# A change to a kernel

A Trainium2 kernel in Tile. Each change is traced through the code before it is run; then its result is given, and at the end why.

## The inputs

From the reference program:

~~~python
D_MODEL = 2048
BATCH = 1
SEQ = 256
DEPTH = 1
NSA_HEADS = 8
NSA_KV_GROUPS = 2
NSA_HEAD_DIM = 128
CMP_LEN = 32
CMP_STRIDE = 16
SLC_BLOCK = 64
SLC_TOPK = 8
WINDOW = 512
WIN_QBLOCK = 128
SLC_QBLOCK = 64
SSD_INNER = D_MODEL
SSD_HEAD_DIM = 64
SSD_HEADS = SSD_INNER // SSD_HEAD_DIM
SSD_GROUPS = 4
SSD_STATE = 128
SSD_CONV = 4
SSD_CHUNK = 128
RET_HEADS = 4
RET_QK_DIM = 128
RET_V_DIM = 256
RET_CHUNK = 128
D_FF = -(-8 * D_MODEL // (3 * 256)) * 256
NSA_Q = NSA_HEADS * NSA_HEAD_DIM
NSA_KV = NSA_KV_GROUPS * NSA_HEAD_DIM
SSD_BC = SSD_GROUPS * SSD_STATE
SSD_CONV_DIM = SSD_INNER + 2 * SSD_BC
RET_QK = RET_HEADS * RET_QK_DIM
RET_V = RET_HEADS * RET_V_DIM
IN_SPLITS = (NSA_Q, 6 * NSA_KV, 3 * NSA_HEADS, SSD_INNER, SSD_CONV_DIM, SSD_HEADS, 2 * RET_QK, RET_V, RET_V, 3 * D_MODEL)
D_IN = sum(IN_SPLITS)
NEG_INF = -1e30
FORCE_SCORE = 1e9
EPS = 1e-6
kernel_name = 'hybrid_nsa_ssd_retention_block'
_first_inputs = setup_inputs
_narrow_inputs = setup_inputs
~~~

## The kernel

This version passes the check below. Parts that the changes do not touch are left out, as marked.

~~~python
import math
from collections import deque
from contextlib import ExitStack
import numpy as np
import concourse.bass as bass
import concourse.tile as tile
from concourse import mybir
F32 = mybir.dt.float32
F32R = mybir.dt.float32r
AF = mybir.ActivationFunctionType
OP = mybir.AluOpType
AX = mybir.AxisListType
PSUM = bass.MemoryType.PSUM
DRAM = bass.MemoryType.DRAM
P = 128
D = 2048
S = 256
NT = 2
KD = D // P
D_FF = 5632
KF = D_FF // P
EPS = 1e-6
NEG = -1e32
O_Q, O_KV, O_Z, O_X, O_B, O_C = 0, 1024, 2584, 4632, 6680, 7192
O_RQ, O_RV, O_RG, O_MG = 7736, 8760, 9784, 10808
NSA_SLOPES = [2.0 ** -(i + 1) for i in range(8)]
NCMP = 15
NC2 = 32
CMP_LEN, CMP_STRIDE = 32, 16
def _constants():
    f = np.float32
    i = np.arange(P)
    parts = {}
    parts["ident"] = np.eye(P, dtype=f)
    tri = (i[:, None] <= i[None, :]).astype(f)
    parts["tri"] = tri
    H, Lc = 4, P
    log_g = np.log1p(-np.exp2(-5.0 - np.arange(H, dtype=np.float64)))
    diff = (i[:, None] - i[None, :]).astype(np.float64)
    dmat = np.where(diff >= 0, np.exp(np.maximum(diff, 0.0) * log_g[:, None, None]), 0.0)
    sc = P ** -0.5
    parts["dmat"] = (dmat.transpose(2, 0, 1) * sc).reshape(P, H * P).astype(f)
    q_dec = np.exp((i + 1.0)[None, :] * log_g[:, None]) * sc
    parts["qdec"] = np.broadcast_to(q_dec.reshape(1, H * P), (P, H * P)).astype(f)
    parts["kdec"] = np.exp((Lc - 1.0 - i)[:, None] * log_g[None, :]).astype(f)
    d1 = (P + i[:, None] - np.arange(2 * P)[None, :]).astype(np.float64)
    parts["dist"] = np.where(d1 >= 0, -d1, NEG).astype(f)
    pos = np.arange(S).reshape(NT, P)
    end = np.arange(NCMP) * CMP_STRIDE + CMP_LEN - 1
    dc = (pos[:, :, None] - end[None, None, :]).astype(np.float64)
    parts["dcmp"] = np.where(dc >= 0, -dc, NEG).transpose(1, 0, 2).reshape(P, NT * NCMP).astype(f)
    parts["anyc"] = (dc >= 0).any(-1).T.astype(f)
    late = ("dmat", "qdec", "kdec")
    off, packed = {}, []
    for names in ([n for n in parts if n not in late], late):
        o = 0
        for n in names:
            off[n] = (o, o + parts[n].shape[1])
            o += parts[n].shape[1]
        packed.append(np.ascontiguousarray(np.concatenate([parts[n] for n in names], axis=1)))
    return packed[0], packed[1], off
_CST, _CSTR, _COFF = _constants()
_POFF = {}
def _params(i):
    def cols(a, n):
        return np.asarray(a).reshape(n, P).T
    parts = {
        "nmix": cols(i["norm_mix"], 16),
        "nffn": cols(i["norm_ffn"], 16),
        "ssdn": cols(i["ssd_norm"], 16),
        "retn": cols(i["ret_norm"], 8),
        "convw": np.asarray(i["conv_w"])[0].reshape(4, 24, P).transpose(2, 0, 1).reshape(P, 96),
        "convb": cols(i["conv_b"], 24),
        "kpe": np.asarray(i["cmp_k_pe"])[0].T,
        "vpe": np.asarray(i["cmp_v_pe"])[0].T,
        "dtb": np.broadcast_to(np.asarray(i["dt_bias"]), (P, 32)),
        "alog": np.broadcast_to(np.asarray(i["a_log"]), (P, 32)),
        "dskip": np.broadcast_to(np.asarray(i["d_skip"]), (P, 32)),
    }
    o = 0
    for n, a in parts.items():
        _POFF[n] = (o, o + a.shape[1])
        o += a.shape[1]
    return np.ascontiguousarray(np.concatenate(list(parts.values()), axis=1))
def _build(tc, a):
    nc = tc.nc
    ctx = ExitStack()
    w_in = a["w_in"]
    def pool(name, bufs=1, side=None, space=None, waits="tile"):
        kw = {}
        if space is not None:
            kw["space"] = space
        if side is not None:
            kw["side"] = side
        if space is not DRAM:
            kw["reuse_waits"] = waits
        es = ExitStack()
        p = es.enter_context(tc.tile_pool(name=name, bufs=bufs, **kw))
        return p, es
    cp, _c = pool("const", side="right")
    ctx.enter_context(_c)
    rawp, _c = pool("raw", 4, side="right")
    ctx.enter_context(_c)
    hlp, _c = pool("hl", 4)
# ... lines 105 to 113 left out
    def act(out, in_, func, **kw):
        nc.scalar.activation(out, in_, func, **kw)
    V = nc.vector
    def aux(name="ax"):
        return xp.tile([P, 512], F32, tag="ax", name=name)
    cst = cp.tile([P, _CST.shape[1]], F32, name="cst")
    prm = cp.tile([P, a["prm"].shape[1]], F32, name="prm")
    with tc.high_priority(offset=100000):
        nc.scalar.dma_start(prm, a["prm"])
    def C(n, of=None):
        lo, hi = _COFF[n]
        return (cst if of is None else of)[:, lo:hi]
    def R(n):
        lo, hi = _POFF[n]
        return prm[:, lo:hi]
    ident = C("ident")
    tri = C("tri")
    mhalf = cp.tile([P, 8], F32, name="mhalf")
    nc.gpsimd.memset(mhalf, -0.5)
    hconv = cp.tile([P, 120], F32, name="hconv")
    def transpose(out, in_):
        n = in_.shape[0]
        nc.tensor.transpose(out, in_, ident[:n, :n])
    def rsqrt(out, in_, scale, eps):
        n = out.shape[1]
        nc.gpsimd.tensor_scalar(out, in_, scale, eps, OP.mult, OP.add)
        nc.gpsimd.tensor_tensor(out, out, mhalf[:, :n], OP.pow)
    urgent, steady, slow = deque(), deque(), deque()
    def pump():
        for q in (urgent, steady, slow):
            if q:
                try:
                    next(q[0])
                except StopIteration:
                    q.popleft()
                return
    def drain(*queues):
        for q in queues:
            while q:
                for _ in q.popleft():
                    pass
    def pause(n):
        for _ in range(n):
            yield
    def stream(xh, xl, K, w, c0, n, evac, tail=0, before=None, fine=False):
        ps = [mp.tile([P, 512], F32, tag="mp", name=f"mp{t}") for t in range(NT)]
        cnt = 0
        held = []
        for kq in range(0, K, 2):
            if before is not None:
                before(kq)
            parts = lambda kq: [slice(0, 1), slice(1, 2)] if fine and kq == 0 else [slice(0, 2)]
            raw = rawp.tile([P, 2, 512], F32, tag="raw", name="raw")
            src = w[kq * P:(kq + 2) * P, c0:c0 + n].rearrange("(k p) c -> p k c", p=P)
            wh = hlp.tile([P, 2, 512], F32R, tag="wh", name="wh")
            wl = hlp.tile([P, 2, 512], F32R, tag="wl", name="wl")
            with tc.high_priority(offset=3000):
                for ks in parts(kq):
                    nc.sync.dma_start(raw[:, ks, :n], src[:, ks, :])
                    act(wh[:, ks, :n], raw[:, ks, :n], AF.Copy)
                    V.tensor_tensor(wl[:, ks, :n], raw[:, ks, :n], wh[:, ks, :n], OP.subtract)
            if kq == K - 4:
                drain(urgent)
            held += [(kq + kk, kk, t, wh, wl) for kk in range(2) for t in range(NT)]
            if kq >= K - 2 * tail and kq < K - 2:
                continue
            if tail and kq == K - 2:
                held.sort(key=lambda e: (e[2], e[0]))
            for k, kk, t, h, l in held:
                ts = slice(t * P, (t + 1) * P)
                o = ps[t][:, :n]
                for i, (xx, ww) in enumerate(((xh, h), (xh, l), (xl, h))):
                    mm = nc.tensor.matmul(o, xx[:, k, ts], ww[:, kk, :n], start=(k == 0 and i == 0),
                                          stop=(k == K - 1 and i == 2))
                    if tail and k >= K - 2 * tail:
                        tc.keep_in_program_order(mm)
                    cnt += 1
                    if cnt % 3 == 0:
                        pump()
                if tail and k == K - 1 and t < NT - 1:
                    evac(t, ps[t][:, :n])
            held = []
        drain(urgent, steady)
        for t in range(NT - 1 if tail else 0, NT):
            evac(t, ps[t][:, :n])
    def to_features(src, c0, scale, s0, dh, dl, k0):
        for b in range(0, 4, 2):
            ps = aux("tf")
# ... lines 202 to 212 left out
    def exchange(pl, src, queue, tag="tq", bufs=1):
        tq = pl.tile([P, 4, 8, 32], F32, tag=tag, name="tq", bufs=bufs)
        st = pl.tile([P, 4, 8, 32], F32, tag="xs", name="st_x", bufs=1)
        for t in range(NT):
            V.transpose(tq.rearrange("p b (f t) q -> p t f b q", t=NT)[:, t], src[:, t, :].rearrange("p (f b q) -> p f b q", f=4, b=4))
        for x in range(4):
            for b in range(4):
                queue.dma_start(st[32 * b:32 * b + 32, x], tq[32 * x:32 * x + 32, b])
        return st
    def quarters(d, k, n):
        return d[:, k:k + n, :].rearrange("p f (t a q) -> p a (f t) q", t=NT, a=4)
    def task_exchange(pl, src, dh, dl, k0, scale=None, gap=24, **kw):
        st = exchange(pl, src, nc.gpsimd, **kw)
        yield from pause(gap)
        oh, ol = quarters(dh, k0, 4), quarters(dl, k0, 4)
        if scale is not None:
            for f in range(4):
                v = st.rearrange("p a (f t) q -> p f a (t q)", f=4)[:, f]
                V.tensor_scalar(v, v, scale[:, f:f + 1], None, OP.mult)
        act(oh, st, AF.Copy)
        V.tensor_tensor(ol, st, oh, OP.subtract)
    uh = ap_.tile([P, KD, S], F32R, tag="ah", name="uh")
    ul = ap_.tile([P, KD, S], F32R, tag="al", name="ul")
    xt_pool, xt_es = pool("xt", side="right")
    xT = xt_pool.tile([P, KD, S], F32, name="xT")
    xsq = xt_pool.tile([P, 2, S], F32, name="xsq")
    xTr = a["xT"].rearrange("(k p) t -> p k t", p=P)
    ones = cp.tile([P, 1], F32, name="ones")
    nc.gpsimd.memset(ones, 1.0)
    idle = xt_pool.tile([P, 384], F32, name="idle")
    V.memset(idle, 0.0)
    warm = cp.tile([P, 1], F32, name="warm")
    def load_x(k, queue):
        queue.dma_start(xT[:, k, :], xTr[:, k, :])
    def use_x(k):
        sv = R("nmix")[:, k:k + 1]
        act(uh[:, k, :], xT[:, k, :], AF.Copy, scale=sv)
        V.scalar_tensor_tensor(ul[:, k, :], xT[:, k, :], sv, uh[:, k, :], OP.mult, OP.subtract)
    def square_x(k):
        if k < 2:
            act(xsq[:, k, :], xT[:, k, :], AF.Square)
        else:
            act(xT[:, k, :], xT[:, k, :], AF.Square)
            V.tensor_tensor(xsq[:, k % 2, :], xsq[:, k % 2, :], xT[:, k, :], OP.add)
    rstd = cp.tile([P, 2], F32, name="rstd")
    hrstd = cp.tile([P, 2], F32, name="hrstd")
    def row_norm(ps):
        for t in range(NT):
            for i in range(2):
                nc.tensor.matmul(ps[:, t:t + 1], xsq[:, i, t * P:(t + 1) * P], ones, start=(i == 0), stop=(i == 1))
        ssq = cp.tile([P, 2], F32, name="ssq")
        V.tensor_copy(ssq, ps[:, 0:2])
        rsqrt(rstd, ssq, 1.0 / D, EPS)
        V.tensor_scalar(hrstd, rstd, 0.5, None, OP.mult)
        V.tensor_scalar(hconv[:, 0:96], R("convw"), 0.5, None, OP.mult)
        V.tensor_scalar(hconv[:, 96:120], R("convb"), 0.5, None, OP.mult)
    def proj(c0, n, evac, **kw):
        stream(uh, ul, KD, w_in, c0, n, evac, **kw)
    nyp, ny_es = pool("nsay")
    bp, b_es = pool("bigT")
    ysh = bp.tile([P, KD, S], F32R, tag="bh", name="ysh")
    ysl = bp.tile([P, KD, S], F32R, tag="bl", name="ysl")
    np1, np1_es = pool("nsa1")
    def evac_to(get, scale=None):
        box = []
        def f(t, ps):
            if not box:
                box.append(get())
            n = ps.shape[1]
            act(box[0][:, t, :n], ps, AF.Copy, scale=(rstd if scale is None else scale)[:, t:t + 1])
        f.box = box
        return f
    def conv_pair(src, c0, ch, dst):
        ps = aux("cv")
        for b in range(2):
            for t in range(NT):
                transpose(ps[:, b * S + t * P: b * S + (t + 1) * P],
                          src[:, t, c0 + b * P: c0 + (b + 1) * P])
                yield
        for b in range(2):
            c = ch + b
            pv = ps[:, b * S:(b + 1) * S]
            d = dst[:, b, :]
            act(d, pv, AF.Identity, scale=hconv[:, 72 + c:73 + c], bias=hconv[:, 96 + c:97 + c])
            for j in range(1, 4):
                wj = hconv[:, (3 - j) * 24 + c:(3 - j) * 24 + c + 1]
                V.scalar_tensor_tensor(d[:, j:], pv[:, :S - j], wj, d[:, j:], OP.mult, OP.add)
        th = sp_.tile([P, 2, S], F32, tag="th", name="th", bufs=2)
        act(th, dst, AF.Tanh)
        V.scalar_tensor_tensor(dst, th, 1.0, dst, OP.add, OP.mult)
    HN = 1056
    hpieces = ((0, 512), (512, 256), (768, 288))
    hps = [[(mp if c == 0 else xp).tile([P, 512], F32, tag="mp" if c == 0 else "ax", name="hp") for _ in range(NT)]
           for c in range(3)]
    with tc.high_priority(offset=90000):
# ... lines 308 to 313 left out
    for k in range(KD):
        raw = xt_pool.tile([P, HN], F32, tag="hraw", name="hraw", bufs=5)
        wh = xt_pool.tile([P, HN], F32R, tag="hwh", name="hwh", bufs=3)
        wl = xt_pool.tile([P, HN], F32R, tag="hwl", name="hwl", bufs=3)
        with tc.high_priority(offset=3000):
# ... lines 319 to 333 left out
        for c, (c0, n) in enumerate(hpieces):
# ... lines 335 to 345 left out
    bt = sp_.tile([P, NT, 512], F32, tag="t4a", name="bt")
    ct = sp_.tile([P, NT, 544], F32, tag="t4b", name="ct")
# ... lines 348 to 350 left out
        c0, n = hpieces[c]
        for t in range(NT):
            act(ct[:, t, c0 - 512:c0 - 512 + n], hps[c][t][:, 0:n], AF.Copy, scale=rstd[:, t:t + 1])
    bc = sp_.tile([P, 8, S], F32, name="bc")
    btok = sp_.tile([P, 4, P], F32, name="btok")
    sm = sp_.tile([P, 10, 64], F32, name="sm")
    def task_b():
        yield from pause(4)
        for c in range(0, 4, 2):
            yield from conv_pair(bt, c * P, 16 + c, bc[:, c:c + 2, :])
        yield from pause(10)
        ps = aux("bk")
        for g in range(4):
            transpose(ps[:, g * P:(g + 1) * P], bc[:, g, 0:P])
            yield
        act(btok, ps.rearrange("p (g n) -> p g n", g=4), AF.Copy)
    steady.append(task_b())
    steady.append(conv_pair(ct, 0, 20, bc[:, 4:6, :]))
    def s64(i):
        return sm[:, i, :]
    def s3(i):
        return sm[:, i, :].rearrange("p (t h) -> p t h", t=NT)
# ... lines 373 to 375 left out
    adram = dp.tile([32, NT, P], F32, name="adram")
    def task_dt():
# ... lines 378 to 393 left out
        ps = aux("acum")
# ... lines 395 to 400 left out
        act_t = sp_.tile([32, NT, P], F32, name="act_t")
# ... lines 402 to 406 left out
    def h8(v):
        return v.rearrange("p (h q) -> p h q", h=8)
    def b64(v):
        return v.unsqueeze(2).broadcast_to([P, 8, 64])
    erows, ys, zs = {}, {}, {}
    def task_decay(g):
        hs = slice(8 * g, 8 * g + 8)
        erow = erows[g] = sp_.tile([P, 8, NT, P], F32, tag="e8", name="erow", bufs=2)
# ... lines 415 to 417 left out
        ps = aux("cb")
# ... lines 419 to 422 left out
        cbm = sp_.tile([P, NT, P], F32, tag="cbm", name="cbm")
# ... lines 424 to 442 left out
    def task_x(g, xg):
        hs = slice(8 * g, 8 * g + 8)
        erow = erows[g]
        xc = sp_.tile([P, 4, S], F32, tag="xc", name="xc")
# ... lines 447 to 449 left out
        xdt = sp_.tile([P, NT, 512], F32, tag="xdt", name="xdt")
        y = ys[g] = sp_.tile([P, NT, 512], F32, tag="y", name="y")
        xw = sp_.tile([P, 512], F32, tag="xw", name="xw")
# ... lines 453 to 462 left out
        ps = aux("st")
        nc.tensor.matmul(ps, btok[:, g, :], xw, start=True, stop=True)
        yield
        prev = sp_.tile([P, 512], F32, tag="prev", name="prev")
# ... lines 467 to 474 left out
        ps = aux("yo")
        nc.tensor.matmul(ps, bc[:, 4 + g, P:S], prev, start=True, stop=True)
        yield
        yo = sp_.tile([P, 512], F32, tag="prev", name="yo")
        V.tensor_tensor(h8(yo), h8(ps), b64(eac[:, hs]), OP.mult)
        V.tensor_tensor(y[:, 1, :], y[:, 1, :], yo, OP.add)
    def task_z(g, zg):
        y = ys[g]
        sq = sp_.tile([P, 4], F32, tag="sq", name="sq")
        for t in range(NT):
            th = sp_.tile([P, 512], F32, tag="th", name="thz", bufs=2)
            act(th, zg[:, t, :], AF.Tanh)
            V.scalar_tensor_tensor(zg[:, t, :], th, 1.0, zg[:, t, :], OP.add, OP.mult)
            V.tensor_tensor(y[:, t, :], y[:, t, :], zg[:, t, :], OP.mult)
            act(zg[:, t, :], y[:, t, :], AF.Square, accum_out=sq[:, t:t + 1])
        rsqrt(sq[:, 2:4], sq[:, 0:2], 1.0 / 512, EPS)
        for t in range(NT):
            V.tensor_scalar(y[:, t, :], y[:, t, :], sq[:, 2 + t:3 + t], None, OP.mult)
        yield from task_exchange(sp_, y, ysh, ysl, 4 * g, R("ssdn")[:, 4 * g:4 * g + 4])
    for g in range(4):
        steady.append(task_decay(g))
        ev = evac_to(lambda: sp_.tile([P, NT, 512], F32, tag="t4a", name="xg"))
        proj(O_X + 512 * g, 512, ev)
        steady.append(task_x(g, ev.box[0]))
        ev = evac_to(lambda: sp_.tile([P, NT, 512], F32, tag="t4b", name="zg"), hrstd)
        proj(O_Z + 512 * g, 512, ev)
        steady.append(task_z(g, ev.box[0]))
    n4 = lambda nm: (lambda: np1.tile([P, NT, 512], F32, tag="n4", name=nm, bufs=2))
# ... lines 503 to 505 left out
    s_es.close()
    mpool, m_es = pool("merge", side="right")
    merged = mpool.tile([P, NT, D], F32, name="merged")
    ynh = nyp.tile([P, 8, S], F32R, name="ynh")
    ynl = nyp.tile([P, 8, S], F32R, name="ynl")
    gp, g_es = pool("mgate", side="right")
    np2, np2_es = pool("nsa2", side="right")
    kTh = np2.tile([P, 2, 2, S], F32R, name="kTh")
    kTl = np2.tile([P, 2, 2, S], F32R, name="kTl")
    vth = np2.tile([P, NT, 2, S], F32R, name="vth")
    vtl = np2.tile([P, NT, 2, S], F32R, name="vtl")
    gates = np2.tile([P, NT, 24], F32, name="gates")
    blk = {}
    for b in range(2):
        blk[b] = np2.tile([P, CMP_LEN, NC2], F32, tag="bp", name=f"blk{b}", bufs=2)
    kch = np2.tile([P, NC2], F32R, name="kch")
    kcl = np2.tile([P, NC2], F32R, name="kcl")
    vch = np2.tile([NCMP, 2, P], F32R, name="vch")
    vcl = np2.tile([NCMP, 2, P], F32R, name="vcl")
    def split(dh, dl, src):
        act(dh, src, AF.Copy)
        V.tensor_tensor(dl, src, dh, OP.subtract)
    def mm3(out, lh, ll, rh, rl, start=True, stop=True):
        nc.tensor.matmul(out, lh, rh, start=start, stop=False)
        yield
        nc.tensor.matmul(out, lh, rl, start=False, stop=False)
        yield
        nc.tensor.matmul(out, ll, rh, start=False, stop=stop)
        yield
    def task_blocks():
        yield from pause(3)
        for b, nm in ((0, "kpe"), (1, "vpe")):
            nc.gpsimd.memset(blk[b].rearrange("p l (g n) -> p l g n", g=2)[:, :, :, NCMP:16], 0.0)
            ps = aux("kc")
            for g in range(2):
                for t in range(NT):
                    transpose(ps[:, g * S + t * P:g * S + (t + 1) * P],
                              kc[:, t, b * S + g * P:b * S + (g + 1) * P])
                    yield
            for g in range(2):
                pv = ps[:, g * S:(g + 1) * S]
                win = bass.AP(tensor=pv.tensor, offset=pv.offset,
                              ap=[list(pv.ap[0]), [1, CMP_LEN], [CMP_STRIDE, NCMP]])
                V.tensor_tensor(blk[b][:, :, g * 16:g * 16 + NCMP], win,
                                R(nm).unsqueeze(2).broadcast_to([P, CMP_LEN, NCMP]), OP.add)
    def task_compress():
        for b, nm in ((0, "k"), (1, "v")):
            w1 = a[f"cmp_{nm}_w1"].rearrange("(l d) e -> d l e", d=P)
            w2 = np2.tile([P, P], F32, tag="w2", name="w2", bufs=2)
            nc.gpsimd.dma_start(w2, a[f"cmp_{nm}_w2"])
            ps = aux("c1")
            for q in range(4):
                wq = np2.tile([P, 8, P], F32, tag="w1", name="wq", bufs=2)
                nc.gpsimd.dma_start(wq, w1[:, 8 * q:8 * q + 8, :])
                for l in range(8):
                    nc.tensor.matmul(ps[:, 0:NC2], wq[:, l, :], blk[b][:, 8 * q + l, :],
                                     start=(q == 0 and l == 0), stop=(q == 3 and l == 7))
                    yield
            u = np2.tile([P, 4, NC2], F32, tag="gelu", name="u")
            act(u[:, 0, :], ps[:, 0:NC2], AF.Copy)
            V.tensor_tensor(u[:, 1, :], u[:, 0, :], u[:, 0, :], OP.mult)
            V.tensor_scalar(u[:, 1, :], u[:, 1, :], 0.044715, 1.0, OP.mult, OP.add)
            V.tensor_tensor(u[:, 1, :], u[:, 1, :], u[:, 0, :], OP.mult)
            act(u[:, 2, :], u[:, 1, :], AF.Tanh, scale=math.sqrt(2.0 / math.pi))
            V.tensor_scalar(u[:, 2, :], u[:, 2, :], 1.0, 0.5, OP.add, OP.mult)
            V.tensor_tensor(u[:, 3, :], u[:, 2, :], u[:, 0, :], OP.mult)
            yield from pause(8)
            ps = aux("c2")
            if b == 0:
                nc.tensor.matmul(ps[:, 0:NC2], w2, u[:, 3, :], start=True, stop=True)
                yield
                split(kch, kcl, ps[:, 0:NC2])
            else:
                for g in range(2):
                    nc.tensor.matmul(ps[0:NCMP, g * P:(g + 1) * P], u[:, 3, g * 16:g * 16 + NCMP], w2,
                                     start=True, stop=True)
                    yield
                split(vch, vcl, ps[0:NCMP, 0:S].rearrange("p (g d) -> p g d", g=2))
    def task_keys(src, sl):
        yield from pause(3)
        ps = aux("kt")
        for g in range(2):
            for t in range(NT):
                transpose(ps[:, g * S + t * P:g * S + (t + 1) * P], src[:, t, g * P:(g + 1) * P])
                yield
        split(kTh[:, :, sl, :], kTl[:, :, sl, :], ps.rearrange("p (g k) -> p g k", g=2))
    steady.append(task_blocks())
    box = {}
    def evac_v(t, b, ps):
        act(vth[:, t, b, :], ps, AF.Copy, scale=rstd[:, t:t + 1])
        V.scalar_tensor_tensor(vtl[:, t, b, :], ps, rstd[:, t:t + 1], vth[:, t, b, :], OP.mult, OP.subtract)
    def evac_ks(t, ps):
        if t == 0:
            box["ks"] = n4("ks")()
        act(box["ks"][:, t, 0:S], ps[:, 0:S], AF.Copy, scale=rstd[:, t:t + 1])
        evac_v(t, 0, ps[:, S:2 * S])
    proj(O_KV + 512, 512, evac_ks)
# ... lines 603 to 607 left out
    def evac_vw(t, ps):
        evac_v(t, 1, ps[:, 0:S])
        act(gates[:, t, :], ps[:, S:S + 24], AF.Tanh, scale=hrstd[:, t:t + 1])
        V.tensor_scalar(gates[:, t, :], gates[:, t, :], 1.0, 0.5, OP.add, OP.mult)
    proj(O_KV + 1280, 280, evac_vw)
    qT = {}
    def task_q(g, q):
        qT[g] = [np2.tile([P, 4, S], F32R, tag=n, name=n) for n in ("qTh", "qTl")]
        yield from pause(3)
        for jp in range(2):
            ps = aux("qt")
            for j in range(2):
                for t in range(NT):
                    transpose(ps[:, j * S + t * P:j * S + (t + 1) * P],
                              q[:, t, (2 * jp + j) * P:(2 * jp + j + 1) * P])
                    yield
            pv = ps.rearrange("p (j q) -> p j q", j=2)
            js = slice(2 * jp, 2 * jp + 2)
            act(qT[g][0][:, js, :], pv, AF.Copy, scale=P ** -0.5)
            V.scalar_tensor_tensor(qT[g][1][:, js, :], pv, P ** -0.5, qT[g][0][:, js, :], OP.mult, OP.subtract)
    def task_attend(g, t):
        nk = (t + 1) * P
        qs = slice(t * P, (t + 1) * P)
        gt = gates[:, t, 12 * g:12 * g + 12].rearrange("p (j b) -> p j b", j=4)
        st = np2.tile([P, 4, 12], F32, tag="st", name="st", bufs=2)
        mx, sm_, fa = st[:, :, 0:3], st[:, :, 3:6], st[:, :, 6:9]
        pc = np2.tile([P, 4, 16], F32, tag="pc", name="pc", bufs=2)
        pcv = pc[:, :, 0:NCMP]
        psc = aux("sc")
        for j in range(4):
            yield from mm3(psc[:, j * 16:(j + 1) * 16], qT[g][0][:, j, qs], qT[g][1][:, j, qs],
                           kch[:, g * 16:(g + 1) * 16], kcl[:, g * 16:(g + 1) * 16])
        pts = []
        for j in range(4):
            h = 4 * g + j
            V.scalar_tensor_tensor(pc[:, j, 0:NCMP], C("dcmp")[:, t * NCMP:(t + 1) * NCMP], NSA_SLOPES[h],
                                   psc[:, j * 16:j * 16 + NCMP], OP.mult, OP.add)
            if j % 2 == 0:
                pt = np2.tile([P, 2, 2, S], F32, tag="w1", name="pt", bufs=2)
                pts.append(pt)
            ps = aux("ss")
            yield from mm3(ps[:, 0:2 * nk], qT[g][0][:, j, qs], qT[g][1][:, j, qs],
                           kTh[:, g, :, 0:nk], kTl[:, g, :, 0:nk])
            dist = C("dist")[:, S - nk:S]
            V.scalar_tensor_tensor(pt[:, j % 2, :, 0:nk], dist.unsqueeze(1).broadcast_to([P, 2, nk]), NSA_SLOPES[h],
                                   ps[:, 0:2 * nk].rearrange("p (b k) -> p b k", b=2), OP.mult, OP.add)
        V.tensor_reduce(mx[:, :, 0], pcv, AX.X, OP.max, negate=True)
        for i in range(2):
            V.tensor_reduce(mx[:, 2 * i:2 * i + 2, 1:3], pts[i][:, :, :, 0:nk], AX.X, OP.max, negate=True)
        for j in range(4):
            act(pc[:, j, 0:NCMP], pc[:, j, 0:NCMP], AF.Exp, bias=mx[:, j, 0:1], accum_out=sm_[:, j, 0:1])
            for b in range(2):
                v = pts[j // 2][:, j % 2, b, 0:nk]
                act(v, v, AF.Exp, bias=mx[:, j, b + 1:b + 2], accum_out=sm_[:, j, b + 1:b + 2])
        V.reciprocal(fa, sm_)
        V.tensor_tensor(fa, fa, gt, OP.mult)
        V.tensor_scalar(fa[:, :, 0], fa[:, :, 0], C("anyc")[:, t:t + 1], None, OP.mult)
        V.tensor_tensor(pcv, pcv, fa[:, :, 0].unsqueeze(2).broadcast_to([P, 4, NCMP]), OP.mult)
        for i in range(2):
            v = pts[i][:, :, :, 0:nk]
            V.tensor_tensor(v, v, fa[:, 2 * i:2 * i + 2, 1:3].unsqueeze(3).broadcast_to([P, 2, 2, nk]), OP.mult)
        yield from pause(24)
        yps = aux("ny")
        ps = aux("pcT")
        for j in range(4):
            transpose(ps[0:NCMP, j * P:(j + 1) * P], pc[:, j, 0:NCMP])
            yield
        pT = np2.tile([P, 2, 512], F32R, tag="bp", name="pcT", bufs=2)
        split(pT[0:NCMP, 0, :], pT[0:NCMP, 1, :], ps[0:NCMP, :])
        todo = [(vch[:, g, :], vcl[:, g, :], pT[0:NCMP, 0, :], pT[0:NCMP, 1, :])]
        for b in range(2):
            for kb in range(t + 1):
                ps = aux("pT")
                for j in range(4):
                    transpose(ps[:, j * P:(j + 1) * P], pts[j // 2][:, j % 2, b, kb * P:(kb + 1) * P])
                    yield
                pT = np2.tile([P, 2, 512], F32R, tag="bp", name="pT", bufs=2)
                split(pT[:, 0, :], pT[:, 1, :], ps)
                yield from mm3(yps, *todo.pop(), start=(b == 0 and kb == 0), stop=False)
                gs = slice(g * P, (g + 1) * P)
                todo.append((vth[:, kb, b, gs], vtl[:, kb, b, gs], pT[:, 0, :], pT[:, 1, :]))
        yield from pause(3)
        yield from mm3(yps, *todo.pop(), start=False, stop=True)
        yv = yps.rearrange("p (j q) -> p j q", j=4)
        split(ynh[:, 4 * g:4 * g + 4, qs], ynl[:, 4 * g:4 * g + 4, qs], yv)
    def nsa_queries(g):
        ev = evac_to(n4("q"))
        proj(O_Q + 512 * g, 512, ev)
        steady.append(task_q(g, ev.box[0]))
        for t in range(NT):
            slow.append(task_attend(g, t))
    nsa_queries(0)
    def merge(b, yh, yl, K, w, after=None, chunks=range(4)):
        for c in chunks:
            cs = slice(c * 512, (c + 1) * 512)
            box = []
            def ev_gate(t, ps):
                if not box:
                    box.append(gp.tile([P, NT, 512], F32, tag="gt", name="gt"))
                act(box[0][:, t, :], ps, AF.Tanh, scale=hrstd[:, t:t + 1])
            proj(O_MG + b * D + c * 512, 512, ev_gate)
            gt = box[0]
            def ev_p(t, ps):
                if b == 1:
                    V.scalar_tensor_tensor(merged[:, t, cs], gt[:, t, :], 1.0, ps, OP.add, OP.mult)
                else:
                    V.scalar_tensor_tensor(gt[:, t, :], gt[:, t, :], 1.0, ps, OP.add, OP.mult)
                    nc.gpsimd.tensor_tensor(merged[:, t, cs], merged[:, t, cs], gt[:, t, :], OP.add)
            stream(yh, yl, K, w, c * 512, 512, ev_p)
            if after is not None:
                after(c)
    merge(1, ysh, ysl, KD, a["p_ssd"], chunks=(0,))
# ... lines 720 to 727 left out
    yrh = ryp.tile([P, 8, S], F32R, name="yrh")
    yrl = ryp.tile([P, 8, S], F32R, name="yrl")
    rp, r_es = pool("ret")
    cstr = rp.tile([P, _CSTR.shape[1]], F32, name="cstr")
    nc.gpsimd.dma_start(cstr, a["cstr"])
    rqT = rp.tile([P, 4, S], F32, name="rqT")
    rkT = rp.tile([P, 4, S], F32, name="rkT")
    qdT = rp.tile([P, 4, P], F32, name="qdT")
    kd = rp.tile([P, 4, P], F32, name="kd")
    rv = rp.tile([P, NT, 1024], F32, name="rv")
    rg = rp.tile([P, NT, 1024], F32, name="rg")
    yy = rp.tile([P, NT, 1024], F32, name="yy")
    rq = rp.tile([P, NT, 512], F32, tag="r4", name="rq", bufs=2)
    rk = rp.tile([P, NT, 512], F32, tag="r4", name="rk", bufs=2)
# ... lines 742 to 758 left out
    def task_ret(heads):
        yield from pause(3)
        for h in heads:
# ... lines 762 to 767 left out
            sT = rp.tile([P, NT, P], F32, tag="sT", name="sT", bufs=2)
# ... lines 769 to 773 left out
            rprev = rp.tile([P, 256], F32, tag="rprev", name="rprev", bufs=2)
# ... lines 775 to 783 left out
            bn = rp.tile([P, NT, 10], F32, tag="bn", name="bn", bufs=2)
# ... lines 785 to 790 left out
    def task_rg(c):
        cs = slice(c * 512, (c + 1) * 512)
        for t in range(NT):
            th = rp.tile([P, 512], F32, tag="rth", name="rth", bufs=2)
            act(th, rg[:, t, cs], AF.Tanh)
            V.scalar_tensor_tensor(rg[:, t, cs], th, 1.0, rg[:, t, cs], OP.add, OP.mult)
            V.tensor_tensor(yy[:, t, cs], yy[:, t, cs], rg[:, t, cs], OP.mult)
        yield from task_exchange(rp, yy[:, :, cs], yrh, yrl, 4 * c, R("retn")[:, 4 * c:4 * c + 4])
# ... lines 799 to 811 left out
    mh = mtp.tile([P, KD, S], F32R, name="mh")
    ml = mtp.tile([P, KD, S], F32R, name="ml")
# ... lines 814 to 830 left out
    fh = ap_.tile([P, KD, S], F32R, tag="ah", name="fh")
    fl = ap_.tile([P, KD, S], F32R, tag="al", name="fl")
    sq2 = cp.tile([P, NT, 4], F32, name="sq2")
    r2 = cp.tile([P, 3, NT], F32, name="r2")
    xres = a["x"].rearrange("(t p) c -> p t c", p=P)
    box = {}
    def open_x2():
        g_es.close()
        m_es.close()
        x2p, box["x2es"] = pool("x2", side="right")
        box["x2"] = x2p.tile([P, NT, D], F32, name="x2")
        for c in range(4):
            nc.gpsimd.dma_start(box["x2"][:, :, c * 512:(c + 1) * 512], xres[:, :, c * 512:(c + 1) * 512])
        box["tmp"], box["tmpes"] = pool("ftmp", side="right")
    def task_f(c):
        if c < 3:
            yield from pause(2)
            yield from task_exchange(box["tmp"], box["x2"][:, :, c * 512:(c + 1) * 512], fh, fl, c * 4,
                                     R("nffn")[:, 4 * c:4 * c + 4], tag="hb", bufs=2)
        else:
            yield from pause(4)
            yield from to_features(box["x2"], c * 512, R("nffn"), c * 4, fh, fl, c * 4)
    for c in range(4):
        cs = slice(c * 512, (c + 1) * 512)
        def ev_o(t, ps):
            if c == 0 and t == 0:
                open_x2()
            x2 = box["x2"]
            V.scalar_tensor_tensor(x2[:, t, cs], ps, 0.5, x2[:, t, cs], OP.mult, OP.add)
            jk = box["tmp"].tile([P, 512], F32, tag="jk", name="jk", bufs=2)
            act(jk, x2[:, t, cs], AF.Square, accum_out=sq2[:, t, c:c + 1])
# ... lines 862 to 872 left out
    hh = hp_.tile([P, KF, S], F32R, name="hh")
    hl = hp_.tile([P, KF, S], F32R, name="hl")
    def task_hidden(hb, i):
        yield from pause(2)
        yield from task_exchange(tmp_p, hb, hh, hl, 4 * i, tag="hb", bufs=2)
    for i in range(11):
        hbox = []
        def ev_g(t, ps):
            if not hbox:
                hbox.append(tmp_p.tile([P, NT, 512], F32, tag="hb", name="hb", bufs=2))
            th = tmp_p.tile([P, 512], F32, tag="jk", name="fth", bufs=2)
            act(th, ps, AF.Tanh, scale=r2[:, 1, t:t + 1])
            V.scalar_tensor_tensor(hbox[0][:, t, :], th, 1.0, ps, OP.add, OP.mult)
        stream(fh, fl, KD, a["w_gate"], i * 512, 512, ev_g)
        hb = hbox[0]
        def ev_u(t, ps):
            V.scalar_tensor_tensor(hb[:, t, :], hb[:, t, :], r2[:, 2, t:t + 1], ps, OP.mult, OP.mult)
        stream(fh, fl, KD, a["w_up"], i * 512, 512, ev_u)
        urgent.append(task_hidden(hb, i))
    nfb = ap_.tile([P, D], F32, tag="ah", name="nfb")
    nc.gpsimd.dma_start(nfb, a["norm_final"].broadcast_to([P, D]))
    sq3 = cp.tile([P, NT, 4], F32, name="sq3")
    r3 = cp.tile([P, NT], F32, name="r3")
    outr = a["out"].rearrange("(t p) c -> p t c", p=P)
    for c in range(4):
        cs = slice(c * 512, (c + 1) * 512)
        def ev_d(t, ps):
            xv, rc = x2[:, t, cs], r3[:, t:t + 1]
            jk = tmp_p.tile([P, 512], F32, tag="jk", name="jk3", bufs=2)
            if c < 3:
# ... lines 903 to 905 left out
                if c == 2:
                    V.tensor_reduce(rc, sq3[:, t, 0:3], AX.X, OP.add)
                    V.tensor_scalar(rc, rc, 1.0 / D, EPS, OP.mult, OP.add)
                return
            with tc.high_priority(offset=6000):
                for i in range(2):
                    hs = slice(i * 256, (i + 1) * 256)
                    V.tensor_tensor(xv[:, hs], xv[:, hs], ps[:, hs], OP.add)
                    act(jk[:, hs], xv[:, hs], AF.Square, accum_out=sq3[:, t, 2 + i:3 + i])
                V.tensor_tensor(sq3[:, t, 2:3], sq3[:, t, 2:3], sq3[:, t, 3:4], OP.add)
                V.scalar_tensor_tensor(rc, sq3[:, t, 2:3], 1.0 / D, rc, OP.mult, OP.add)
                nc.gpsimd.tensor_tensor(rc, rc, mhalf[:, 0:1], OP.pow)
                for q in range(4):
                    qs = slice(q * 512, (q + 1) * 512)
                    if q == 3:
                        V.scalar_tensor_tensor(x2[:, t, qs], x2[:, t, qs], rc, nfb[:, qs], OP.mult, OP.mult)
                    elif q == 1:
                        act(x2[:, t, qs], x2[:, t, qs], AF.Copy, scale=rc)
                    else:
                        V.tensor_scalar(x2[:, t, qs], x2[:, t, qs], rc, None, OP.mult)
                    (nc.scalar if q == 1 else nc.sync).dma_start(outr[:, t, qs], x2[:, t, qs])
        stream(hh, hl, KF, a["w_down"], c * 512, 512, ev_d, tail=3 if c == 3 else 0)
    h_es.close()
    tmp_es.close()
    x2_es.close()
    ctx.close()
def _arrays(i):
    i = {k: np.asarray(v) for k, v in i.items()}
    arr = {"x": i["x"][0], "xT": i["x"][0].T, "prm": _params(i), "cst": _CST, "cstr": _CSTR, "norm_final": i["norm_final"].reshape(1, D)}
    for n in ("w_in", "cmp_k_w1", "cmp_k_w2", "cmp_v_w1", "cmp_v_w2", "p_nsa", "p_ssd", "p_ret",
              "w_out", "w_gate", "w_up", "w_down"):
        arr[n] = i[n][0]
    return {n: np.ascontiguousarray(v) for n, v in arr.items()}
def kernel(**inputs):
    import concourse.bacc as bacc
# ... lines 941 to 943 left out
    for n, v in _arrays(inputs).items():
        arrays[f"in_{n}_dram"] = v
        aps[n] = nc.dram_tensor(f"in_{n}_dram", v.shape, mybir.dt.from_np(v.dtype), kind="ExternalInput").ap()
    aps["out"] = nc.dram_tensor("out_0_dram", (S, D), F32, kind="ExternalOutput").ap()
    with tile.TileContext(nc, schedule_with_timeline_sim=True) as tc:
        _build(tc, aps)
    r = run_bass_kernel_spmd(nc, [arrays], core_ids=[0])
    return np.asarray(r.results[0]["out_0_dram"]).reshape(1, S, D)
~~~

## The check

Each version is built for the chip and then run in the instruction-level simulator with its race detector on. The run must end, and the outputs must be finite and agree with the reference within bounds. A version can fail by a data race, a semaphore race, a deadlock, NaN or inf, wrong values, a read of memory that it has not written, or a refusal by the build. The simulator fills memory that was never written with NaN and refuses most reads of bytes that still belong to an earlier tile. Tile gives a tile its slot at its first write; tiles of one tag take their slots in the order in which the code first writes them, while other ready work may be reordered; a deadlock over slots is found when the kernel is built.

## Change 1, to the kernel above

~~~diff
--- before.py
+++ after.py
@@ -44,22 +44,25 @@
     parts["qdec"] = np.broadcast_to(q_dec.reshape(1, H * P), (P, H * P)).astype(f)
     parts["kdec"] = np.exp((Lc - 1.0 - i)[:, None] * log_g[None, :]).astype(f)
     d1 = (P + i[:, None] - np.arange(2 * P)[None, :]).astype(np.float64)
-    parts["dist"] = np.where(d1 >= 0, -d1, NEG).astype(f)
+    dist = np.where(d1 >= 0, -d1, NEG)
     pos = np.arange(S).reshape(NT, P)
     end = np.arange(NCMP) * CMP_STRIDE + CMP_LEN - 1
     dc = (pos[:, :, None] - end[None, None, :]).astype(np.float64)
-    parts["dcmp"] = np.where(dc >= 0, -dc, NEG).transpose(1, 0, 2).reshape(P, NT * NCMP).astype(f)
+    dcmp = np.concatenate([np.where(dc >= 0, -dc, NEG), np.full((NT, P, 1), NEG)], axis=2)
+    parts["dist0"] = np.concatenate([dist[:, P:], dcmp[0], dist[:, P:]], axis=1).astype(f)
+    parts["dist1"] = np.concatenate([dist[:, P:], dist[:, :P], dcmp[1], dist], axis=1).astype(f)
     parts["anyc"] = (dc >= 0).any(-1).T.astype(f)
     late = ("dmat", "qdec", "kdec")
+    nsa = ("dist0", "dist1", "anyc")
     off, packed = {}, []
-    for names in ([n for n in parts if n not in late], late):
+    for names in ([n for n in parts if n not in late + nsa], late, nsa):
         o = 0
         for n in names:
             off[n] = (o, o + parts[n].shape[1])
             o += parts[n].shape[1]
         packed.append(np.ascontiguousarray(np.concatenate([parts[n] for n in names], axis=1)))
-    return packed[0], packed[1], off
-_CST, _CSTR, _COFF = _constants()
+    return (*packed, off)
+_CST, _CSTR, _CSTN, _COFF = _constants()
 _POFF = {}
 def _params(i):
     def cols(a, n):
@@ -269,6 +272,7 @@
     def proj(c0, n, evac, **kw):
         stream(uh, ul, KD, w_in, c0, n, evac, **kw)
     nyp, ny_es = pool("nsay")
+    cbst = [nyp.tile([P, CMP_LEN // 2, P], F32R, tag=f"yn{i}", name=f"cbst{i}") for i in range(2)]
     bp, b_es = pool("bigT")
     ysh = bp.tile([P, KD, S], F32R, tag="bh", name="ysh")
     ysl = bp.tile([P, KD, S], F32R, tag="bl", name="ysl")
@@ -506,22 +510,26 @@
     s_es.close()
     mpool, m_es = pool("merge", side="right")
     merged = mpool.tile([P, NT, D], F32, name="merged")
-    ynh = nyp.tile([P, 8, S], F32R, name="ynh")
-    ynl = nyp.tile([P, 8, S], F32R, name="ynl")
     gp, g_es = pool("mgate", side="right")
     np2, np2_es = pool("nsa2", side="right")
-    kTh = np2.tile([P, 2, 2, S], F32R, name="kTh")
-    kTl = np2.tile([P, 2, 2, S], F32R, name="kTl")
+    NK = 2 * S + 16
+    kTh = np2.tile([P, 2, NK], F32R, name="kTh")
+    kTl = np2.tile([P, 2, NK], F32R, name="kTl")
     vth = np2.tile([P, NT, 2, S], F32R, name="vth")
     vtl = np2.tile([P, NT, 2, S], F32R, name="vtl")
     gates = np2.tile([P, NT, 24], F32, name="gates")
     blk = {}
     for b in range(2):
         blk[b] = np2.tile([P, CMP_LEN, NC2], F32, tag="bp", name=f"blk{b}", bufs=2)
-    kch = np2.tile([P, NC2], F32R, name="kch")
-    kcl = np2.tile([P, NC2], F32R, name="kcl")
-    vch = np2.tile([NCMP, 2, P], F32R, name="vch")
-    vcl = np2.tile([NCMP, 2, P], F32R, name="vcl")
+    vch = np2.tile([P, 2, P], F32R, name="vch")
+    vcl = np2.tile([P, 2, P], F32R, name="vcl")
+    cstn = np2.tile([P, _CSTN.shape[1]], F32, name="cstn")
+    nc.gpsimd.dma_start(cstn, a["cstn"])
+    pcz = np2.tile([P, 4, P], F32, name="pcz")
+    cscr = np2.tile([P, 2, NK], F32, tag="w1", name="cscr", bufs=2).rearrange("p a b -> p (a b)")
+    hs, w2, uz = (cscr[:, i * S:(i + 1) * S].rearrange("p (b e) -> p b e", b=2) for i in range(3))
+    u = cscr[:, 3 * S:4 * S].rearrange("p (i n) -> p i n", i=4)
+    fold = cscr[:, 4 * S:4 * S + NC2]
     def split(dh, dl, src):
         act(dh, src, AF.Copy)
         V.tensor_tensor(dl, src, dh, OP.subtract)
@@ -548,39 +556,61 @@
                               ap=[list(pv.ap[0]), [1, CMP_LEN], [CMP_STRIDE, NCMP]])
                 V.tensor_tensor(blk[b][:, :, g * 16:g * 16 + NCMP], win,
                                 R(nm).unsqueeze(2).broadcast_to([P, CMP_LEN, NCMP]), OP.add)
+            for i in range(2):
+                v = blk[b][:, 16 * i:16 * i + 16, :]
+                h = cbst[i][:, :, 64 * b:64 * b + NC2]
+                act(h, v, AF.Copy)
+                V.tensor_tensor(cbst[i][:, :, 64 * b + NC2:64 * b + 2 * NC2], v, h, OP.subtract)
+        for z in (uz, pcz):
+            nc.gpsimd.memset(z, 0.0)
+        V.tensor_tensor(fold[0:64, :], ident[0:64, 0:NC2], ident[0:64, NC2:2 * NC2], OP.add)
+        V.tensor_tensor(fold[64:P, :], ident[64:P, 64:64 + NC2], ident[64:P, 64 + NC2:P], OP.add)
     def task_compress():
+        w1 = [a[f"cmp_{nm}_w1"].rearrange("(l d) e -> d l e", d=P) for nm in ("k", "v")]
         for b, nm in ((0, "k"), (1, "v")):
-            w1 = a[f"cmp_{nm}_w1"].rearrange("(l d) e -> d l e", d=P)
-            w2 = np2.tile([P, P], F32, tag="w2", name="w2", bufs=2)
-            nc.gpsimd.dma_start(w2, a[f"cmp_{nm}_w2"])
-            ps = aux("c1")
-            for q in range(4):
-                wq = np2.tile([P, 8, P], F32, tag="w1", name="wq", bufs=2)
-                nc.gpsimd.dma_start(wq, w1[:, 8 * q:8 * q + 8, :])
-                for l in range(8):
-                    nc.tensor.matmul(ps[:, 0:NC2], wq[:, l, :], blk[b][:, 8 * q + l, :],
-                                     start=(q == 0 and l == 0), stop=(q == 3 and l == 7))
+            nc.gpsimd.dma_start(w2[:, b, :], a[f"cmp_{nm}_w2"])
+        ps = aux("c1")
+        for q in range(8):
+            raw = rawp.tile([P, 4, 2, P], F32, tag="raw", name="craw")
+            wh = hlp.tile([P, 4, 2 * P], F32R, tag="wh", name="cwh")
+            wl = hlp.tile([P, 4, 2 * P], F32R, tag="wl", name="cwl")
+            rv_ = raw.rearrange("p l b e -> p l (b e)")
+            with tc.high_priority(offset=2000):
+                for b in range(2):
+                    nc.sync.dma_start(raw[:, :, b, :], w1[b][:, 4 * q:4 * q + 4, :])
+                act(wh, rv_, AF.Copy)
+                V.tensor_tensor(wl, rv_, wh, OP.subtract)
+            yield from pause(5)
+            for l in range(4):
+                for i, ww in enumerate((wh, wl)):
+                    nc.tensor.matmul(ps[:, 0:2 * P], cbst[q // 4][:, (4 * q + l) % 16, :], ww[:, l, :],
+                                     start=(q == 0 and l == 0 and i == 0), stop=(q == 7 and l == 3 and i == 1))
                     yield
-            u = np2.tile([P, 4, NC2], F32, tag="gelu", name="u")
-            act(u[:, 0, :], ps[:, 0:NC2], AF.Copy)
-            V.tensor_tensor(u[:, 1, :], u[:, 0, :], u[:, 0, :], OP.mult)
-            V.tensor_scalar(u[:, 1, :], u[:, 1, :], 0.044715, 1.0, OP.mult, OP.add)
-            V.tensor_tensor(u[:, 1, :], u[:, 1, :], u[:, 0, :], OP.mult)
-            act(u[:, 2, :], u[:, 1, :], AF.Tanh, scale=math.sqrt(2.0 / math.pi))
-            V.tensor_scalar(u[:, 2, :], u[:, 2, :], 1.0, 0.5, OP.add, OP.mult)
-            V.tensor_tensor(u[:, 3, :], u[:, 2, :], u[:, 0, :], OP.mult)
-            yield from pause(8)
-            ps = aux("c2")
-            if b == 0:
-                nc.tensor.matmul(ps[:, 0:NC2], w2, u[:, 3, :], start=True, stop=True)
-                yield
-                split(kch, kcl, ps[:, 0:NC2])
-            else:
-                for g in range(2):
-                    nc.tensor.matmul(ps[0:NCMP, g * P:(g + 1) * P], u[:, 3, g * 16:g * 16 + NCMP], w2,
-                                     start=True, stop=True)
-                    yield
-                split(vch, vcl, ps[0:NCMP, 0:S].rearrange("p (g d) -> p g d", g=2))
+        act(hs, ps[:, 0:2 * P].rearrange("p (b e) -> p b e", b=2), AF.Copy)
+        yield from pause(4)
+        ps = aux("cf")
+        for b in range(2):
+            r = slice(64 * b, 64 * b + 64)
+            nc.tensor.matmul(ps[:, b * NC2:(b + 1) * NC2], hs[r, b, :], fold[r, :], start=True, stop=True)
+            yield
+        act(u[:, 0, :], ps[:, 0:2 * NC2], AF.Copy)
+        V.tensor_tensor(u[:, 1, :], u[:, 0, :], u[:, 0, :], OP.mult)
+        V.tensor_scalar(u[:, 1, :], u[:, 1, :], 0.044715, 1.0, OP.mult, OP.add)
+        V.tensor_tensor(u[:, 1, :], u[:, 1, :], u[:, 0, :], OP.mult)
+        act(u[:, 2, :], u[:, 1, :], AF.Tanh, scale=math.sqrt(2.0 / math.pi))
+        V.tensor_scalar(u[:, 2, :], u[:, 2, :], 1.0, 0.5, OP.add, OP.mult)
+        V.tensor_tensor(u[:, 3, 0:NC2], u[:, 2, 0:NC2], u[:, 0, 0:NC2], OP.mult)
+        gn = lambda i: u[:, i, NC2:].rearrange("p (g n) -> p g n", g=2)
+        V.tensor_tensor(uz[:, :, 0:16], gn(2), gn(0), OP.mult)
+        yield from pause(8)
+        ps = aux("c2")
+        nc.tensor.matmul(ps[:, 0:NC2], w2[:, 0, :], u[:, 3, 0:NC2], start=True, stop=True)
+        yield
+        for g in range(2):
+            nc.tensor.matmul(ps[:, P + g * P:P + (g + 1) * P], uz[:, g, :], w2[:, 1, :], start=True, stop=True)
+            yield
+        split(kTh[:, :, S:S + 16], kTl[:, :, S:S + 16], ps[:, 0:NC2].rearrange("p (g n) -> p g n", g=2))
+        split(vch, vcl, ps[:, P:P + S].rearrange("p (g d) -> p g d", g=2))
     def task_keys(src, sl):
         yield from pause(3)
         ps = aux("kt")
@@ -588,7 +618,13 @@
             for t in range(NT):
                 transpose(ps[:, g * S + t * P:g * S + (t + 1) * P], src[:, t, g * P:(g + 1) * P])
                 yield
-        split(kTh[:, :, sl, :], kTl[:, :, sl, :], ps.rearrange("p (g k) -> p g k", g=2))
+        pv = ps.rearrange("p (g k) -> p g k", g=2)
+        if sl == 0:
+            for i in range(2):
+                o, v = slice(i * P, (i + 1) * P), pv[:, :, (1 - i) * P:(2 - i) * P]
+                split(kTh[:, :, o], kTl[:, :, o], v)
+        else:
+            split(kTh[:, :, S + 16:NK], kTl[:, :, S + 16:NK], pv)
     steady.append(task_blocks())
     box = {}
     def evac_v(t, b, ps):
@@ -631,55 +667,58 @@
         gt = gates[:, t, 12 * g:12 * g + 12].rearrange("p (j b) -> p j b", j=4)
         st = np2.tile([P, 4, 12], F32, tag="st", name="st", bufs=2)
         mx, sm_, fa = st[:, :, 0:3], st[:, :, 3:6], st[:, :, 6:9]
-        pc = np2.tile([P, 4, 16], F32, tag="pc", name="pc", bufs=2)
-        pcv = pc[:, :, 0:NCMP]
-        psc = aux("sc")
-        for j in range(4):
-            yield from mm3(psc[:, j * 16:(j + 1) * 16], qT[g][0][:, j, qs], qT[g][1][:, j, qs],
-                           kch[:, g * 16:(g + 1) * 16], kcl[:, g * 16:(g + 1) * 16])
+        lo, dist = (P, C("dist0", cstn)) if t == 0 else (0, C("dist1", cstn))
+        cols = ((0, 2 * P + 16),) if t == 0 else ((0, S + 16), (S + 16, NK))
         pts = []
         for j in range(4):
             h = 4 * g + j
-            V.scalar_tensor_tensor(pc[:, j, 0:NCMP], C("dcmp")[:, t * NCMP:(t + 1) * NCMP], NSA_SLOPES[h],
-                                   psc[:, j * 16:j * 16 + NCMP], OP.mult, OP.add)
             if j % 2 == 0:
-                pt = np2.tile([P, 2, 2, S], F32, tag="w1", name="pt", bufs=2)
+                pt = np2.tile([P, 2, NK], F32, tag="w1", name="pt", bufs=2)
                 pts.append(pt)
-            ps = aux("ss")
-            yield from mm3(ps[:, 0:2 * nk], qT[g][0][:, j, qs], qT[g][1][:, j, qs],
-                           kTh[:, g, :, 0:nk], kTl[:, g, :, 0:nk])
-            dist = C("dist")[:, S - nk:S]
-            V.scalar_tensor_tensor(pt[:, j % 2, :, 0:nk], dist.unsqueeze(1).broadcast_to([P, 2, nk]), NSA_SLOPES[h],
-                                   ps[:, 0:2 * nk].rearrange("p (b k) -> p b k", b=2), OP.mult, OP.add)
-        V.tensor_reduce(mx[:, :, 0], pcv, AX.X, OP.max, negate=True)
+            for c0, c1 in cols:
+                ps = aux("ss")
+                yield from mm3(ps[:, 0:c1 - c0], qT[g][0][:, j, qs], qT[g][1][:, j, qs],
+                               kTh[:, g, lo + c0:lo + c1], kTl[:, g, lo + c0:lo + c1])
+                V.scalar_tensor_tensor(pt[:, j % 2, c0:c1], dist[:, c0:c1], NSA_SLOPES[h], ps[:, 0:c1 - c0],
+                                       OP.mult, OP.add)
+        def wide(i, j=None):
+            v = pts[i]
+            ap = [list(v.ap[0]), [NK, 2], [nk + 16, 2], [1, nk]]
+            w = bass.AP(tensor=v.tensor, offset=v.offset, ap=ap)
+            return w if j is None else w[:, j]
         for i in range(2):
-            V.tensor_reduce(mx[:, 2 * i:2 * i + 2, 1:3], pts[i][:, :, :, 0:nk], AX.X, OP.max, negate=True)
+            V.tensor_reduce(mx[:, 2 * i:2 * i + 2, 0], pts[i][:, :, nk:nk + 16], AX.X, OP.max, negate=True)
+            V.tensor_reduce(mx[:, 2 * i:2 * i + 2, 1:3], wide(i), AX.X, OP.max, negate=True)
         for j in range(4):
-            act(pc[:, j, 0:NCMP], pc[:, j, 0:NCMP], AF.Exp, bias=mx[:, j, 0:1], accum_out=sm_[:, j, 0:1])
+            v = pts[j // 2][:, j % 2, nk:nk + 16]
+            act(v, v, AF.Exp, bias=mx[:, j, 0:1], accum_out=sm_[:, j, 0:1])
             for b in range(2):
-                v = pts[j // 2][:, j % 2, b, 0:nk]
+                v = pts[j // 2][:, j % 2, b * (nk + 16):b * (nk + 16) + nk]
                 act(v, v, AF.Exp, bias=mx[:, j, b + 1:b + 2], accum_out=sm_[:, j, b + 1:b + 2])
         V.reciprocal(fa, sm_)
         V.tensor_tensor(fa, fa, gt, OP.mult)
-        V.tensor_scalar(fa[:, :, 0], fa[:, :, 0], C("anyc")[:, t:t + 1], None, OP.mult)
-        V.tensor_tensor(pcv, pcv, fa[:, :, 0].unsqueeze(2).broadcast_to([P, 4, NCMP]), OP.mult)
+        V.tensor_scalar(fa[:, :, 0], fa[:, :, 0], C("anyc", cstn)[:, t:t + 1], None, OP.mult)
+        pc = pcz
         for i in range(2):
-            v = pts[i][:, :, :, 0:nk]
-            V.tensor_tensor(v, v, fa[:, 2 * i:2 * i + 2, 1:3].unsqueeze(3).broadcast_to([P, 2, 2, nk]), OP.mult)
+            js = slice(2 * i, 2 * i + 2)
+            V.tensor_tensor(pc[:, js, 0:16], pts[i][:, :, nk:nk + 16],
+                            fa[:, js, 0].unsqueeze(2).broadcast_to([P, 2, 16]), OP.mult)
+            V.tensor_tensor(wide(i), wide(i), fa[:, js, 1:3].unsqueeze(3).broadcast_to([P, 2, 2, nk]), OP.mult)
         yield from pause(24)
         yps = aux("ny")
         ps = aux("pcT")
         for j in range(4):
-            transpose(ps[0:NCMP, j * P:(j + 1) * P], pc[:, j, 0:NCMP])
+            transpose(ps[:, j * P:(j + 1) * P], pc[:, j, :])
             yield
         pT = np2.tile([P, 2, 512], F32R, tag="bp", name="pcT", bufs=2)
-        split(pT[0:NCMP, 0, :], pT[0:NCMP, 1, :], ps[0:NCMP, :])
-        todo = [(vch[:, g, :], vcl[:, g, :], pT[0:NCMP, 0, :], pT[0:NCMP, 1, :])]
+        split(pT[:, 0, :], pT[:, 1, :], ps)
+        todo = [(vch[:, g, :], vcl[:, g, :], pT[:, 0, :], pT[:, 1, :])]
         for b in range(2):
             for kb in range(t + 1):
                 ps = aux("pT")
                 for j in range(4):
-                    transpose(ps[:, j * P:(j + 1) * P], pts[j // 2][:, j % 2, b, kb * P:(kb + 1) * P])
+                    c0 = nk + 16 + kb * P if b == 1 else ((1 - kb) * P if t == 1 else 0)
+                    transpose(ps[:, j * P:(j + 1) * P], pts[j // 2][:, j % 2, c0:c0 + P])
                     yield
                 pT = np2.tile([P, 2, 512], F32R, tag="bp", name="pT", bufs=2)
                 split(pT[:, 0, :], pT[:, 1, :], ps)
@@ -696,6 +735,8 @@
         steady.append(task_q(g, ev.box[0]))
         for t in range(NT):
             slow.append(task_attend(g, t))
+    ynh = nyp.tile([P, 8, S], F32R, tag="yn0", name="ynh")
+    ynl = nyp.tile([P, 8, S], F32R, tag="yn1", name="ynl")
     nsa_queries(0)
     def merge(b, yh, yl, K, w, after=None, chunks=range(4)):
         for c in chunks:
@@ -931,7 +972,7 @@
     ctx.close()
 def _arrays(i):
     i = {k: np.asarray(v) for k, v in i.items()}
-    arr = {"x": i["x"][0], "xT": i["x"][0].T, "prm": _params(i), "cst": _CST, "cstr": _CSTR, "norm_final": i["norm_final"].reshape(1, D)}
+    arr = {"x": i["x"][0], "xT": i["x"][0].T, "prm": _params(i), "cst": _CST, "cstr": _CSTR, "cstn": _CSTN, "norm_final": i["norm_final"].reshape(1, D)}
     for n in ("w_in", "cmp_k_w1", "cmp_k_w2", "cmp_v_w1", "cmp_v_w2", "p_nsa", "p_ssd", "p_ret",
               "w_out", "w_gate", "w_up", "w_down"):
         arr[n] = i[n][0]
~~~

### Trace

1. The diff, hunk by hunk.
- Constants: `dist`, `dcmp` become `dist0` (272 columns) and `dist1` (528); these and `anyc` move to `_CSTN`.
- `cbst[0..1]`, F32R `[P,16,128]`, pool `nsay`, tags `yn0`, `yn1`.
- `kTh/kTl` become `[P,2,528]`; `kch/kcl` go; `vch/vcl` become `[P,2,P]`; new `cstn`, `pcz`, and `cscr` (tag `w1`) cut into `hs`, `w2`, `uz`, `u`, `fold`.
- `task_blocks` fills `cbst`, zeroes `uz` and `pcz`, builds `fold`.
- `task_compress`: weights through tags `raw`, `wh`, `wl`; PSUM tiles `c1`, `cf`, `c2`.
- `task_keys`: new column placement.
- `task_attend`: merged score row, `wide()`, full-height transposes of `pcz`.
- `ynh/ynl` take tags `yn0/yn1`; `cstn` joins the inputs.

2. Is `cscr` sized and written before it is read? It has 2×528 = 1056 floats: `hs` 0:256, `w2` 256:512, `uz` 512:768, `u` 768:1024, `fold` 1024:1056. The parts fit exactly and do not overlap. `uz` is zeroed in `task_blocks`, `w2[:, b, :]` comes by DMA, `hs` by `act`, and `u[:, 0..2, :]` are written over all 64 columns. Of `u[:, 3]` only `0:NC2` is written and only `0:NC2` is read. `fold[0:64]` and `fold[64:P]` cover all partitions, and both SBUF inputs of each add start on the same partition.

3. Is `cbst` complete? For b = 0, 1 and i = 0, 1, `h` fills columns 64b:64b+32 and the subtract fills 64b+32:64b+64, so all 128 columns are written. The source `blk[b]` has columns 15 and 31 from the memset and the rest from the `win` add. The bytes are 16×128×4 = 8192, equal to `ynh` at 8×256×4. `ynh` is first written at the end of `task_attend`, after the last `c1` matmul has read `cbst`. Lines 603 to 607, which presumably queue `task_compress` and `task_keys`, are left out.

4. The `c1` accumulation. Trip q=0, l=0 uses `cbst[0][:, 0, :]`; q=4, l=0 uses `cbst[1][:, 0, :]`, position 16; q=7, l=3 uses `cbst[1][:, 15, :]`, position 31. Each matches `w1[b][:, 4q+l, :]`. There are 64 matmuls into `ps[:, 0:256]`, with `start` on the first alone. Output partitions are k-high 0:32, k-low 32:64, v-high 64:96, v-low 96:128. Summing high and low with `wh` and `wl` gives the full product.

5. Do the shared tags `raw/wh/wl` deadlock? The new tiles are 4×256×4 = 4096 bytes, the same as 2×512×4. `task_compress` holds one `wh/wl` pair per q over 5 pauses and 8 matmuls. `stream` pumps 4 times per `kq` and holds one pair while pumping. Over 13 pumps the stream takes about 3 more pairs, each released by its own matmuls, which stand earlier in the code. With `hl` at 4 slots, one held pair leaves three in rotation, so no cycle forms.

6. The `cf` matmuls, by hand. The lines are `ps = aux("cf")` and `nc.tensor.matmul(ps[:, b * NC2:(b + 1) * NC2], hs[r, b, :], fold[r, :], start=True, stop=True)` with `r = slice(64 * b, 64 * b + 64)`.
- b=0: operands on SBUF partitions 0:64, K=64, M=128, output `ps[0:128, 0:32]`.
- b=1: operands on partitions 64:128, output `ps[0:128, 32:64]`.

The values are right in principle. `fold[p, n]` is 1 at p = n and p = 32+n (plus 64 for b=1), so the result is `[e, n]` = high + low. The second `start` clears bits and not data, and nothing accumulates on the first result.

7. Are those two writes allowed to share the bank? The Trainium skill's page "TensorE: Matmul & The Clock Gate" states that the row tile position is the start partition of the operands, and that matmuls in distinct row groups run concurrently, a few ns apart. So b=0 is row tile 0 and b=1 is row tile 64. Both write one `aux` tile, `[P, 512]` fp32, which is 2048 bytes and one bank, over all four quadrants. The Trainium skill's page "PSUM — Partial Sum Buffer" states that different row tiles may not access one bank at the same time, that software must synchronise them, and that such writes raise the collision error at 4 or more fp32 columns. Here each writes 32.

8. Does anything order them? Between the two stands only `yield`. The column ranges 0:32 and 32:64 are disjoint, so there is no data dependence. Tile gives two TensorE instructions queue order only. In-order start and end does not stop an overlap, and the second matmul carries no wait on the first's completion. When pumped from `stream`, three full-array matmuls into an `mp` bank are traced between them, but no edge ties these to the pair, and ready work may be reordered. Under a `drain` of its queue nothing at all is traced between. Both become ready at the same event, the `act` that writes `hs`. The printed lines leave this pair of PSUM writes unordered: a bank conflict.

9. The `c2` matmuls all have K=128 from partition 0, one row tile, into columns 0:32, 128:256, 256:384. `uz[:, g, 16:128]` is zero, so rows 16 to 127 of `vch` are 0. Row 15 comes from the zero block and is gelu(0) = 0. `ps[:, 128:384]` is wholly written before `split`.

10. Key layout against `dist`. `kTh` columns: 0:128 selected keys 128:256, 128:256 selected keys 0:128, 256:272 compressed, 272:528 window.
- t=0: `lo` = 128, columns 128:400, which is selected 0:128, compressed, window 0:128. `dist0` is `dist[:, P:]`, `dcmp[0]`, `dist[:, P:]`, with distance i−k. It matches.
- t=1: `dist1` begins with `dist[:, P:]` for keys 128:256 (i−k), then `dist[:, :P]` for keys 0:128 (128+i−k). It matches. N is 272 and 256, each within a bank.

11. `wide` and the transposes. For t=0 the branches lie at 0:128 and 144:272; for t=1 at 0:256 and 272:528, ending at `NK`. All of these columns are written by the `cols` loop. `c0` for t=1, b=0 is 128 for kb=0 and 0 for kb=1, agreeing with step 10; for b=1 it is 272 and 400. The padded 16th compressed column has `NEG`. It gives exp 0 on rows with a valid block, and `anyc` zeroes the rows without one. `pcz[:, j, 16:128]` stays 0 from the memset.

12. Tag `w1`, two slots. `cscr` holds one until the `c2` matmuls, and the two `pt` tiles are written later. Space: `w1` grows 128 bytes a slot; `cstn` adds 3208 bytes, `pcz` 2048, `kTh/kTl` 256, while `cst` shrinks 1152 and `w2`, `gelu`, `pc`, `kch/kcl` go. The 16 KiB of `yn0/yn1` replace the former `ynh/ynl` in the same pool. The total cannot be formed from the printed lines.

13. Weighing. Shapes, coverage and arithmetic close in steps 2 to 6 and 9 to 11, and slots close in steps 5 and 12. Space remains a smaller risk at build. The one open fault is the pair of `cf` matmuls from row tiles 0 and 64 writing one PSUM bank with no wait between them. The forecast is a data race, a PSUM bank conflict, reported at the second `cf` matmul.

Verdict before the run: it fails with a data race (chance of passing: 27 in 100).

### Result

The version failed with a data race.

~~~text
PsumBankConflict: PSUM bank conflict (core 0): PE WRITE(cf_3627) and the earlier PE WRITE(cf_3627) both use PSUM bank 6, partitions 0-31, and nothing orders them: the earlier instruction is PE instruction #1923 and engine PE is only synchronized with PE instructions through #1907. PSUM collision: two Tensor Engine matmuls from different row tiles (stationary operands at SBUF partitions 0 and 64, tiling mode 64x128) write the same PSUM bank quadrant (partitions 0-127 and 0-127) without ordering. The PE array runs different row tiles of one tiling mode concurrently; on trn2 this is NRT error 1004 (PSUM_COLLISION) at 4 or more fp32 columns per matmul and silently wrong sums at 1-2 columns.
Prior Instruction I-3628 :  PE Matmult wait:S[Activation_49]>=300 out=[dt.float32@cf_3627_set:[[512, 128], [1, 32]]] in=[dt.float32@cscr_2639_set+1024:[[1056, 64], [1, 32]], dt.float32@cscr_2639_set:[[1056, 64], [1, 128]]] start_tensor_calc=True stop_tensor_calc=True tile_size=(64, 128) tile_position=(0, 0) 
Current Instruction I-3632 :  PE Matmult out=[dt.float32@cf_3627_set+32:[[512, 128], [1, 32]]] in=[dt.float32@cscr_2639_set+68608:[[1056, 64], [1, 32]], dt.float32@cscr_2639_set+67712:[[1056, 64], [1, 128]]] start_tensor_calc=True stop_tensor_calc=True tile_size=(64, 128) tile_position=(64, 0)  update:S[PE_49]+=8
~~~

## Trying a fix

Steps 7 and 8 found this fault: I-3628 at tile_position (0, 0) and I-3632 at (64, 0) write columns 0:32 and 32:64 of one `cf` tile in bank 6, and PE is only synchronized through #1907. A PSUM tile for each row tile removes the shared bank.

~~~diff
--- before.py
+++ after.py
@@ -589,10 +589,10 @@
         act(hs, ps[:, 0:2 * P].rearrange("p (b e) -> p b e", b=2), AF.Copy)
         yield from pause(4)
-        ps = aux("cf")
         for b in range(2):
             r = slice(64 * b, 64 * b + 64)
-            nc.tensor.matmul(ps[:, b * NC2:(b + 1) * NC2], hs[r, b, :], fold[r, :], start=True, stop=True)
-            yield
-        act(u[:, 0, :], ps[:, 0:2 * NC2], AF.Copy)
+            ps = aux("cf")
+            nc.tensor.matmul(ps[:, 0:NC2], hs[r, b, :], fold[r, :], start=True, stop=True)
+            yield
+            act(u[:, 0, b * NC2:(b + 1) * NC2], ps[:, 0:NC2], AF.Copy)
         V.tensor_tensor(u[:, 1, :], u[:, 0, :], u[:, 0, :], OP.mult)
         V.tensor_scalar(u[:, 1, :], u[:, 1, :], 0.044715, 1.0, OP.mult, OP.add)
~~~

Two live PSUM tiles never share a bank, and if the second `cf` takes the first one's slot it waits for the `act` that reads it. Each tile is read directly after its matmul, so the pair needs no second slot at once. Both halves of `u[:, 0, :]` are still written before use. SBUF sizes are unchanged. The main risk is a fault in the attention part, which the failed run may not have reached. Chance of passing: 80 in 100.

The patched version passed the check.

The patched version passed, which confirms that separate tiles end the bank conflict and that the later attention lines satisfy the check; it was not run on a chip. This cures the fault. Where the second `cf` tile takes the first one's slot, the second matmul waits for the `act` and an overlap of the pair is given up; with another slot it stays possible. The printed code shows no other such pair.

## Why change 1 failed

The deciding rule stands in the Trainium skill's page "PSUM — Partial Sum Buffer": different row tiles may not write one bank at once, and software must synchronise them. Before the change, each matmul of `task_compress` took its operands from partition 0, so one row tile wrote each tile and queue order was enough.

A chip would be harmed if the two writes overlap, which no wait in the failing version prevents: that page reports collision error 1004 at 4 or more fp32 columns, and each matmul here writes 32 (not run on a chip).

The trace in hindsight. Steps 7 and 8 decided it and hold: row tiles 0 and 64, one bank, no wait, reported at the second `cf` matmul.

Which of step 8's two cases holds, pumping from `stream` or draining, and step 12's timing of `pt` after `cscr` depend on left-out queueing lines; step 3 guessed at them openly. Step 5 covered `hl` only, not `raw`. The failing version was built and ran, which settles the space doubt of steps 12 and 13 and the slot questions of steps 5 and 12. The patched version differs only in the `cf` lines, and its pass supports steps 2 to 4 and 9 to 11 in the simulator.

To carry over. When a change adds matmuls whose operands start at different SBUF partitions (here 0 and 64), check whether their outputs fall in one PSUM bank and the same 32-partition quadrant with no wait between them. Disjoint columns and TensorE queue order do not keep different row tiles apart.
